# A change to a kernel

A Trainium2 kernel in raw Bass. Each change is traced through the code before it is run; then its result is given, and at the end why.

## The inputs

From the reference program:

~~~python
D_MODEL = 1024
BATCH = 1
SEQ = 1024
DEPTH = 2
DEC_BATCH = 8
DEC_SEQ = 1
PAST_LEN = 1024
PAGE_SIZE = 128
N_A = DEPTH // 2
N_B = DEPTH - N_A
M_HEADS = 4
M_DK = 128
M_DV = 256
M_CHUNK = 64
M_IN = 2 * M_HEADS * M_DK + 2 * M_HEADS * M_DV + 2 * M_HEADS
D_FF = 2816
CONV_W = 3
MLA_HEADS = 16
Q_LORA = 384
KV_LORA = 256
QK_NOPE = 64
QK_ROPE = 32
V_HEAD = 64
ROPE_THETA = 10000.0
Q_BLOCK = 128
ATT_SCALE = (QK_NOPE + QK_ROPE) ** -0.5
EPS = 1e-6
kernel_name = 'yoco_mlstm_mla_convffn_adaln_step'
~~~

## The kernel

This version passes the check below. Parts that the changes do not touch are left out, as marked.

~~~python
from contextlib import ExitStack, contextmanager
import concourse.bass as bass
from concourse import mybir
F32 = mybir.dt.float32
F32R = mybir.dt.float32r
I32 = mybir.dt.int32
ALU = mybir.AluOpType
ACT = mybir.ActivationFunctionType
AX = mybir.AxisListType
P = 128
D = 1024
KT = D // P
SEQ = 1024
NS = 8
NT = SEQ + NS
CH = NT // 3
NC9 = NS + 1
HEADS = 4
# ... lines 19 to 21 left out
EPS = 1e-6
MH = 16
KVL = 256
QL = 384
ATT_SCALE = float(64 + 32) ** -0.5
BIG = 1e30
SH1, SC1, GT1, SH2, SC2, GT2 = 0, 8, 16, 24, 32, 40
# ... lines 29 to 35 stand in the diff
FF_UNITS = 3 * NF
U_DKV = U_FF0 + FF_UNITS
U_DQ = U_DKV + 3
U_PAIR = U_DQ + 3
UPP = 6
U_FF1 = U_PAIR + 4 * UPP
NU = U_FF1 + FF_UNITS
T_N0 = 0
T_GATES = 1
T_COLS = 2
T_HEAD, TPH = 3, 22
T_N1 = T_HEAD + HEADS * TPH
T_FF0 = T_N1 + 1
TPF = 12
FF_FILLS = 4 + 10 * TPF + 8
T_N2 = T_FF0 + FF_FILLS
T_DKV = T_N2 + 1
T_CKN = T_DKV + 3
T_DQ = T_CKN + 1
T_QN = T_DQ + 3
T_PAIR, TPP, TP1 = T_QN + 1, 50, 21
T_SAMP = T_PAIR + 4 * TPP
TPS = 4
T_N3 = T_SAMP + NS * TPS
T_FF1 = T_N3 + 1
T_N4 = T_FF1 + FF_FILLS
# ... lines 62 to 65 left out
        self.eng, self.sem, self.base, self.k, self.i, self.per = eng, sem, 0, 0, None, 0
    def done(self, ins):
        ins.then_inc(self.sem, 1)
        self.k += 1
    def sync(self):
        at = self.base + self.k
        self.eng.wait_ge(self.sem, at if self.i is None else self.i * self.per + at)
    def link(self, ins):
        self.done(ins)
        self.sync()
# ... lines 76 to 78 left out
        self.k, self.per = 0, per
# ... lines 80 to 88 left out
def program(nc, t, ctx):
    def sb(name, shape, dt=F32, scope=ctx):
        return scope.enter_context(nc.sbuf_tensor(name, shape, dt))
    def sem(name):
        return ctx.enter_context(nc.semaphore(name))
    ps = ctx.enter_context(nc.psum_tensor("ps", [P, 8, 512], F32))
# ... lines 95 to 98 left out
    def flat(T, n, off=0):
        o = 1536 * (T % 2) + off
        return psf[:, o:o + n]
    START, LIMIT = 16512, 229344
    class Region:
        def __init__(self, at):
            self.at = at
        def __call__(self, name, shape, dt=F32):
            n = 4
            for d in shape[1:]:
                n *= d
            n = (n + 31) // 32 * 32
            out = nc.alloc_sbuf_tensor_at(name, shape, dt, offset=self.at)
            self.at += n
            assert self.at <= LIMIT, (name, self.at, LIMIT)
            return out
    R = Region(START)
# ... lines 116 to 119 left out
    araw = [R(f"ada_raw{j}", [P, KT, P]) for j in range(2)]
    mod = R("mod", [P, NMOD, NC9])
    b_ada = R("b_ada", [P, NMOD])
    sc = R("silu_c", [P, KT, NC9])
    amul = R("norm_mul", [P, KT, NC9])
    gn = R("norm_gain", [P, 6, KT])
    gf = R("final_gain", [P, KT])
# ... lines 127 to 133 stand in the diff
    hnh_m, hnl_m = R("hn_head_m", [P, KT, NT], F32R), R("hn_rest_m", [P, KT, NT], F32R)
    o_nbuf = R.at
# ... lines 136 to 139 left out
    R.at = o_pair
    oh, ol = R("o_head", [P, 2, NT], F32R), R("o_rest", [P, 2, NT], F32R)
    squares = Region(o_pair)("h_squares", [P, NCK, DV])
    o_hs = R.at
# ... lines 144 to 156 left out
    sd, sh, sq2 = R("s_den", [P, 2, NS]), R("s_h", [P, 2, NS]), R("s_sq", [P, 2, NS])
# ... lines 158 to 164 stand in the diff
    Q = Region(o_hs)
    t3 = Q("gate_cols", [96, SEQ])
    rows = Q("gate_rows", [HEADS, 3, NT])
# ... lines 168 to 181 left out
    B0 = dict(hnh=hnh_m, hnl=hnl_m, acc=acc_m, rstd=rstd_m,
              sq=nbuf_m[:, 0:2048].rearrange("p (j n) -> p j n", j=2),
              xr=nbuf_m[:, 0:2048].rearrange("p (j n) -> p j n", j=2),
              hf=nbuf_m[:, 2048:4096].rearrange("p (j n) -> p j n", j=2))
    R = Region(LIMIT - 2 * 4 * KT * P)
# ... lines 187 to 199 stand in the diff
        d["cw"], d["cwl"] = R(f"conv_w{n}", [P, NF, 4]), R(f"conv_w_now{n}", [P, 2, 4])
        d["cb"], d["cbl"] = R(f"conv_buf{n}", [P, NF, 2, NS]), R(f"conv_buf_now{n}", [P, 2, 2, NS])
        d["co"], d["keep"] = R(f"conv_out{n}", [P, NF, 10]), R(f"conv_keep{n}", [P, 2, 10])
        d["cv"], d["sil"] = nbuf[:, 0:NT], nbuf[:, NT:2 * NT]
# ... lines 204 to 212 stand in the diff
    L["cos"], L["sin"] = R("cos", [P, NT]), R("sin", [P, NT])
# ... lines 214 to 216 left out
    o_L = R.at
    hn_L = [R("hn_head_l", [P, KT, NT], F32R)]
    hn_L.append(R("hn_rest_l", [P, KT, NT], F32R))
# ... lines 220 to 226 stand in the diff
    L["ta0"], L["tb0"] = L["sqt"], nbuf_l[:, 0:NT]
    BL = dict(hnh=hn_L[0], hnl=hn_L[1], acc=acc_l, rstd=rstd_l,
              sq=nbuf_l[:, 0:2048].rearrange("p (j n) -> p j n", j=2),
              xr=nbuf_l[:, 0:2048].rearrange("p (j n) -> p j n", j=2),
# ... lines 231 to 237 stand in the diff
    N["amask"] = R("causal_mask", [P, P])
    N["nm"], N["rs"], N["ri"] = R("neg_max", [P, 2]), R("row_sum", [P, 4]), R("row_inv", [P, 2])
    o_att = R.at
# ... lines 241 to 247 left out
    R = Region(o_att)
# ... lines 249 to 259 left out
    Z["nm"], Z["rs"], Z["ri"] = R("z_neg_max", [MH, 1]), R("z_sum", [MH, 1]), R("z_inv", [MH, 1])
# ... lines 261 to 267 stand in the diff
    x_loaded = sem("x_loaded")
    ones_ready = sem("ones_ready")
# ... lines 270 to 278 left out
    conv_loaded = sem("conv_loaded")
# ... lines 280 to 285 stand in the diff
    full = sem("full")
# ... lines 287 to 296 stand in the diff
    hn_ready = sem("hn_ready")
# ... lines 298 to 351 left out
    a_loaded = [sem("a_loaded0"), sem("a_loaded1")]
    free = [sem("free0"), sem("free1")]
# ... lines 354 to 356 left out
    A = Steps(nc.scalar, act_step)
    def fl(eng, T, i=0, tper=0):
        eng.wait_ge(full, T + 1 + i * tper)
    def ev(eng, T, i=0, tper=0):
        eng.wait_ge(free[T % 2], T // 2 + 1 + i * (tper // 2))
    def take(T, i=0, tper=0):
        if not (isinstance(i, int) and T // 2 + i * (tper // 2) == 0):
            nc.tensor.wait_ge(free[T % 2], T // 2 + i * (tper // 2))
    def load_unit(u, i=0, per=0, n=KT):
        if not (isinstance(i, int) and u + i * per < 2):
            nc.sync.wait_ge(w_split, u - 1 + i * per)
        at = u + i * per
        nc.sync.dma_start(raw[u % 2][:, 0:n, :], t["w_units"][bass.ds(at, 1), :, 0:n, :]
                          .rearrange("a p k c -> p (a k) c")).then_inc(w_loaded[u % 2], 16)
    def split_unit(u, i, per, free_fill, tper, n=KT):
# ... lines 372 to 375 left out
        pool.tensor_tensor(hi[s][:, 0:n, :], raw[u % 2][:, 0:n, :],
                           ones[:, :].unsqueeze(1).to_broadcast([P, n, P]), ALU.mult).then_inc(w_head, 1)
        pool.wait_ge(w_head, u + 1 + i * per)
        pool.tensor_tensor(lo[s][:, 0:n, :], raw[u % 2][:, 0:n, :], hi[s][:, 0:n, :].bitcast(F32),
                           ALU.subtract).then_inc(w_split, 1)
    def ring(u):
        return (u % 2) if u < U_FF0 else (u - U_FF0) % 3
    def load_ada(u, i=0, per=0):
        if not (isinstance(i, int) and u + i * per < 2):
            nc.sync.wait_ge(a_used, u - 1 + i * per)
# ... lines 386 to 408 stand in the diff
            for c, (a, b) in enumerate(cols):
                mm = nc.tensor.matmul(out(c), w, v[:, a:b], start=(first and p_ == 0),
# ... lines 411 to 413 left out
    def pe_up(u, i, per, T, tper, xh, xl, wait_k=None):
        pe, s = nc.tensor, ring(u + per)
        pe.wait_ge(w_split, u + 1 + i * per)
        take(T, i, tper)
        for kt in range(KT):
            if wait_k is not None:
                pe.wait_ge(hn_ready, wait_k + kt)
# ... lines 421 to 431 left out
    def dve_add_down(T, i, tper, gate, tmp):
        dve = nc.vector
        for m in range(KT):
# ... lines 435 to 441 left out
            dve.scalar_tensor_tensor(x[:, m, 2 * CH:SEQ], v[:, 2, 0:SEQ - 2 * CH], g,
                                     x[:, m, 2 * CH:SEQ], ALU.mult, ALU.add).then_inc(x_done, 1)
            dve.tensor_tensor(tmp[:, m, :], v[:, 2, SEQ - 2 * CH:CH], mod[:, gate + m, 1:NC9],
                              ALU.mult).then_inc(free[(T + m) % 2], 1)
        ev(dve, T + KT - 1, i, tper)
        dve.tensor_tensor(x[:, :, SEQ:NT], x[:, :, SEQ:NT], tmp[:, :, :], ALU.add)\
           .then_inc(x_done, 1)
    def act_squares(n, x_final, B):
# ... lines 450 to 456 stand in the diff
        x_final(KT)
        act.activation(nsm[:, :, :], x[:, :, SEQ:NT], ACT.Square).then_inc(sq_ready, 1)
    def x_in(k):
# ... lines 460 to 528 stand in the diff
                                  hnh[:, k - 1, 0:SEQ].bitcast(F32), ALU.subtract)\
                   .then_inc(hn_ready, 1)
    def act_norm_out(n, shift_tile, B, used=None):
# ... lines 532 to 534 left out
        for k in range(KT):
            act.wait_ge(xr_ready, 8 * n + k + 1)
            if k >= 2:
                act.wait_ge(hn_ready, 9 * n + k)
            act.activation(B["hf"][:, k % 2, :], B["xr"][:, k % 2, :], ACT.Identity,
                           bias=mod[:, shift_tile + k, 0:1], scale=amul[:, k, 0:1])\
               .then_inc(xr_used, 1)
            act.wait_ge(xr_used, 8 * n + k + 1)
            act.activation(B["hnh"][:, k, 0:SEQ], B["hf"][:, k % 2, :], ACT.Copy).then_inc(hf_ready, 1)
    def ff_units():
# ... lines 545 to 566 stand in the diff
            split_unit(U + k, 0, 0, last if k < 3 else T, 0)
        with nc.gpsimd.Fori(1, 11) as i:
            for k in range(6):
# ... lines 570 to 576 stand in the diff
            for g in range(2):
# ... lines 578 to 584 stand in the diff
            pe_down([U2, U2 + 1], i, per, T2, tper, [(hh[:, f, :], hl[:, f, :]) for f in range(2)])
        with pe.Fori(1, 11) as i:
# ... lines 587 to 594 stand in the diff
    def conv_tile(S_dve, F, f, i, T, tper, hbase):
# ... lines 596 to 604 left out
        S_dve.done(dve.tensor_copy(F["keep"][:, f, 0:2], a[:, SEQ:SEQ + 2]))
        S_dve.link(dve.tensor_copy(F["keep"][:, f, 2:10], a[:, 2 + SEQ:]))
# ... lines 607 to 612 left out
        dve.scalar_tensor_tensor(cv[:, SEQ:NT], F["cbl"][:, f, 0, :], w(0), cv[:, SEQ:NT],
                                 ALU.mult, ALU.add).then_inc(cv_ready, 1)
        fl(dve, T + 1, i, tper)
        dve.wait_ge(sil_ready, hbase + 2 * i + f + 1)
        dve.tensor_tensor(ht[:, f, :].rearrange("p (c n) -> p c n", n=CH),
                          si[:, :].rearrange("p (c n) -> p c n", n=CH), slot(T + 1),
                          ALU.mult).then_inc(free[(T + 1) % 2], 1)
    def rest_of_h(F, f, i, hbase):
        nc.vector.wait_ge(hh_ready, hbase + 2 * i + f + 1)
        nc.vector.tensor_tensor(F["hl"][:, f, :], F["htmp"][:, f, :], F["hh"][:, f, :].bitcast(F32),
                                ALU.subtract).then_inc(h_ready, 1)
    def dve_ffn(S, n, layer, T, F, gate, ada):
        dve = nc.vector
# ... lines 626 to 647 stand in the diff
    def act_ffn(n, layer, T, F):
# ... lines 649 to 671 left out
    def sp_mlstm(M):
# ... lines 673 to 697 left out
        def units(h, ks):
            for k in ks:
# ... lines 700 to 711 stand in the diff
        rest_of_head(0)
        with sp.Fori(1, HEADS) as h:
# ... lines 714 to 719 left out
        sp.wait_ge(head_free, HEADS)
        head_outs(HEADS - 1)
        sp.wait_ge(head_out, 64 * HEADS)
# ... lines 723 to 787 left out
    def pe_mlstm(M):
        pe = nc.tensor
        hnh, hnl = M["hnh"], M["hnl"]
# ... lines 791 to 795 left out
        mm.then_inc(full, 1)
        qT, kT, vT, va, p_, wk, qw, ca, hs = (M[n] for n in ("qT", "kT", "vT", "va", "p", "wk", "qw", "caug", "hs"))
        ck = lambda a, c: a[:, c * P:(c + 1) * P]
        with pe.Fori(0, HEADS) as h:
# ... lines 800 to 805 stand in the diff
                for c in range(NCK):
                    mm = pe.transpose(flat(T(k), P, c * P), ck(src, c), ident[:, :])
                mm.then_inc(full, 1)
# ... lines 809 to 812 left out
            mm.then_inc(full, 1)
            take(T(8), h, TPH)
# ... lines 815 to 820 stand in the diff
                    bb = 4 * g + b
                    mm = pe.matmul(flat(T(8), DV, b * DV), ident[0:NS, bb:bb + 1].to_broadcast([NS, P]),
# ... lines 823 to 836 left out
            mm.then_inc(full, 1)
# ... lines 838 to 845 stand in the diff
                pe.matmul(H, ck(p_, c), va[:, c, :], start=True, stop=False)
                pe.wait_ge(c_upd, 1 + c + 8 * h)
                pe.matmul(flat(T(9), DV + 1, 1024), wk[:, c, :], va[:, c, :], start=True, stop=True)\
# ... lines 849 to 857 stand in the diff
# ... lines 858 to 860 left out
                mm.then_inc(full, 1)
# ... lines 862 to 864 left out
    def act_mlstm(M):
        act = nc.scalar
        act_rows(M)
        with A.loop(0, HEADS, M["act_per"]) as h:
# ... lines 869 to 880 left out
            for c in range(NCK):
                ins = act.activation(M["wk"][:, c, :], flat(T(4), P, c * P), ACT.Copy,
                                     scale=M["colh"][:, 1, c:c + 1])
# ... lines 884 to 917 left out
    def dve_mlstm(S, M):
# ... lines 919 to 921 left out
        with S.loop(0, HEADS, M["dve_per"]) as h:
# ... lines 923 to 944 left out
            for j in range(2):
                fl(dve, T(5 + j), h, TPH)
                dve.tensor_copy(M["va"][:, :, j * P:(j + 1) * P],
                                flat(T(5 + j), SEQ).rearrange("p (c n) -> p c n", n=P))\
                   .then_inc(free[T(5 + j) % 2], 1)
            fl(dve, T(7), h, TPH)
            dve.wait_ge(decay_ready, 1 + h)
            dve.tensor_tensor(M["p"][:, :], flat(T(7), SEQ), M["dm"][:, :, :].rearrange("p c n -> p (c n)"),
# ... lines 953 to 958 stand in the diff
# ... lines 959 to 978 left out
            fl(dve, T(8), h, TPH)
            dve.tensor_scalar(M["sv"][:, 0, :], flat(T(8), NS, 1024 + 64), 1.0 / DV, EPS, ALU.mult, ALU.add)\
# ... lines 981 to 987 stand in the diff
# ... lines 988 to 992 left out
# ... lines 993 to 999 stand in the diff
            S.link(dve.reciprocal(hd[:, 1, :], hd[:, 0, :]))
# ... lines 1001 to 1008 left out
            dve.tensor_tensor(hs[:, :, 0:DV], hs[:, :, 0:DV],
                              hd[:, 0, :].unsqueeze(2).to_broadcast([P, NCK, DV]), ALU.mult)\
# ... lines 1011 to 1016 stand in the diff
# ... lines 1017 to 1019 left out
                dve.scalar_tensor_tensor(of[:, j, 0:SEQ], flat(T(12 + j), SEQ), M["ghl"][:, j:j + 1],
                                         M["so"][:, j, 0:SEQ], ALU.mult, ALU.mult)\
                   .then_inc(free[T(12 + j) % 2], 1)
# ... lines 1023 to 1025 left out
            for j in range(2):
                dve.wait_ge(oh_ready, j + 1 + 2 * h)
# ... lines 1028 to 1033 stand in the diff
    NG = len(GROUPS)
    def pool_mla():
# ... lines 1036 to 1040 left out
        used = [2, 3, 23, 24, 49, 49]
# ... lines 1042 to 1045 left out
    def sp_mla():
# ... lines 1047 to 1050 left out
        with nc.sync.Fori(0, 4) as i:
            for k in range(UPP):
                load_unit(U_PAIR + k, i, UPP, 2 if k in (1, 3) else KT)
# ... lines 1054 to 1069 stand in the diff
        if tiles == 3:
# ... lines 1071 to 1078 stand in the diff
        for k in range(tiles):
            dve.wait_ge(lat_head, first + k + 1)
# ... lines 1081 to 1093 stand in the diff
    def dve_latent(S, B, L):
        dve = nc.vector
        T = T_DKV + 2
# ... lines 1097 to 1100 left out
        dve.tensor_tensor(c3(tb[64:96, :]), slot(T)[96:128], c3(sin[96:128, :]), ALU.mult)\
           .then_inc(free[T % 2], 1)
        ev(dve, T)
# ... lines 1104 to 1115 stand in the diff
        ckh, ckl, cqh, cql = L["ckh"], L["ckl"], L["cqh"], L["cql"]
# ... lines 1117 to 1421 left out
    def dve_samples(S, Z, L, N):
# ... lines 1423 to 1460 left out
            S.done(dve.tensor_copy(Z["at"][r, :, :], v[r, :, e, :]))
        S.sync()
        dve.sem_inc(z_dve, 1)
        dve.wait_ge(a_used, NMOD + KT)
        S.link(dve.tensor_tensor(nsm[:, :, :], ps[:, 6, 0:KT * NS].rearrange("p (k b) -> p k b", b=NS),
                                 mod[:, MODL + GT1:MODL + GT1 + KT, 1:NC9], ALU.mult))
        dve.tensor_tensor(x[:, :, SEQ:NT], x[:, :, SEQ:NT], nsm[:, :, :], ALU.add).then_inc(x_done, 1)
    block = ctx.enter_context(nc.Block())
    @block.sync
    def _(sp):
        for dst, name in ((sc, "c"), (b_ada, "b_ada"), (gn, "gains"), (ident, "ident"), (cmask, "cmask"),
                          (reset, "reset"), (gf, "g_final"), (gh, "g_head"), (bg, "b_gates"), (m0, "state_m")):
# ... lines 1473 to 1482 stand in the diff
                sp_mla()
# ... lines 1484 to 1490 stand in the diff
            if l == 0:
# ... lines 1492 to 1498 left out
        sp.wait_ge(out_done, 16 * 8)
# ... lines 1500 to 1529 stand in the diff
        act.dma_start(N["amask"][:, :], t["amask"]).then_inc(tables_in, 16)
        act.wait_ge(out_done, 16 * 6)
# ... lines 1532 to 1577 stand in the diff
        dve.wait_ge(tables_in, 48)
# ... lines 1579 to 1591 stand in the diff
# ... lines 1592 to 1594 left out
def kernel(**a):
# ... lines 1596 to 1601 left out
    tr = _np.transpose
    def up(w):
        return tr(w.reshape(8, 128, -1, 128), (2, 1, 0, 3))
# ... lines 1605 to 1612 left out
    units = [up(wg)]
# ... lines 1614 to 1632 left out
    w_o = down(a["w_o"][0])
    for i in range(4):
        for pp in range(2):
# ... lines 1636 to 1643 left out
            uv[0, :, 0:2] = tr(wuv[:, :, hs].reshape(2, 128, 128), (1, 0, 2))
# ... lines 1645 to 1651 stand in the diff
    row = _np.arange(128)
# ... lines 1653 to 1705 left out
~~~

## The check

Each version is built for the chip and then run in the instruction-level simulator with its race detector on. The run must end, and the outputs must be finite and agree with the reference within bounds. A version can fail by a data race, a semaphore race, a deadlock, NaN or inf, wrong values, a read of memory that it has not written, or a refusal by the build. The simulator fills memory that was never written with NaN and refuses most reads of bytes that still belong to an earlier tile.

## Change 1, to the kernel above

~~~diff
--- before.py
+++ after.py
@@ -29,7 +29,8 @@
 MODL = 48
 SHKV, SCKV = 96, 104
 NMOD = 112
-ADA_HEAD, ADA_FF = 6, 6
+G_HEAD, GPH = 4, 3
+G_FF = G_HEAD + GPH * HEADS
 U_GATES = 0
 U_HEAD, UPH = 1, 8
 U_FF0 = U_HEAD + HEADS * UPH
@@ -127,7 +128,7 @@
     ident = R("ident", [P, P])
     ones = R("ones", [P, P])
     nsm = R("norm_samples", [P, KT, NS])
-    var, dev, inv = R("var", [P, 9]), R("dev", [P, 9]), R("inv", [P, 9])
+    eps = R("eps", [P, 1])
     tmp = R("x_samples_add", [P, KT, NS])
     BASE = R.at
     R = Region(BASE)
@@ -158,7 +159,8 @@
     sv, hv, hd = R("s_var", [P, 2, NS]), R("h_var", [P, 3, NCK]), R("h_den", [P, 2, NCK])
     gh, ghl = R("g_head", [P, HEADS, 2]), R("g_head_now", [P, 2])
     bg, m0, mp = R("b_gates", [HEADS, 2]), R("m_old", [HEADS, NS]), R("m_prev", [HEADS, NCK])
-    acc_m = Region(o_hs)("norm_acc_m", [P, 1152])
+    ada_rows = [R("ada_rows_m", [NC9, 2, 512])]
+    acc_m = Region(o_hs)("norm_acc_m", [P, NT])
     rstd_m = Region(o_bc)("rstd_m", [P, NT])
     Q = Region(o_pair)
     g_, li, lf, m_ = (Q(n, [HEADS, NT]) for n in ("gate_g", "gate_li", "gate_lf", "gate_m"))
@@ -187,13 +189,14 @@
     hi.append(R("w_hi2", [P, KT, P], F32R))
     lo.append(R("w_lo2", [P, KT, P], F32R))
     TOP = LIMIT - 2 * 4 * KT * P
+    ada_rows.append(Region(TOP - 4096)("ada_rows_f", [NC9, 2, 512]))
     def ffn_buffers(n):
         R = Region(BASE)
         d = {}
         d["hnh"], d["hnl"] = R(f"hn_head_f{n}", [P, KT, NT], F32R), R(f"hn_rest_f{n}", [P, KT, NT], F32R)
         nbuf = R(f"norm_buf_f{n}", [P, 4096])
         d["hh"], d["hl"] = R(f"h_head{n}", [P, 2, NT], F32R), R(f"h_rest{n}", [P, 2, NT], F32R)
-        d["acc"] = R(f"norm_acc_f{n}", [P, 1152])
+        d["acc"] = R(f"norm_acc_f{n}", [P, NT])
         d["aext"] = R(f"a_ext{n}", [P, 2, 2 + NT])
         d["rstd"] = R(f"rstd_f{n}", [P, NT])
         d["htmp"] = R(f"h_tmp{n}", [P, 2, NT])
@@ -204,9 +207,11 @@
         d["sq"] = d["xr"] = nbuf[:, 0:2048].rearrange("p (j n) -> p j n", j=2)
         d["hf"] = nbuf[:, 2048:4096].rearrange("p (j n) -> p j n", j=2)
         d["tmp"] = tmp
-        assert R.at <= TOP
+        assert R.at <= TOP - 4096
         return d
     F0, F1 = ffn_buffers(0), ffn_buffers(1)
+    R = Region(BASE)
+    B1 = dict(F0, sq=R("norm_squares_f0", [P, 2, SEQ]), acc=R("norm_sum_f0", [P, NT]))
     R = Region(BASE)
     L = {}
     L["ckh"], L["ckl"] = R("ck_head", [P, 2, NT], F32R), R("ck_rest", [P, 2, NT], F32R)
@@ -220,7 +225,7 @@
     nbuf_l = R("norm_buf_l", [P, 4 * NT])
     L["ckr"] = R("ck_raw", [P, 2, NT])
     L["sqt"] = nbuf_l[:, 3 * NT:4 * NT]
-    acc_l = R("norm_acc_l", [P, 1152])
+    acc_l = R("norm_acc_l", [P, NT])
     rstd_l = R("rstd_l", [P, NT])
     assert R.at <= TOP, (R.at, TOP)
     L["cqr"] = nbuf_l[:, 0:3 * NT].rearrange("p (j n) -> p j n", j=3)
@@ -231,7 +236,7 @@
               hf=nbuf_l[:, 2048:4096].rearrange("p (j n) -> p j n", j=2))
     R = Region(o_L)
     sq_l = R("norm_squares_l", [P, 2, SEQ])
-    B2 = dict(BL, sq=sq_l, acc=R("norm_sum_l", [P, 1152]))
+    B2 = dict(BL, sq=sq_l, acc=R("norm_sum_l", [P, NT]))
     R = Region(o_L)
     L["cqh"], L["cql"] = R("cq_head", [P, 3, NT], F32R), R("cq_rest", [P, 3, NT], F32R)
     N = dict(qsn=qsn, qsp=qsp, act_per=PER["act_n"], dve_per=PER["dve_n"])
@@ -261,7 +266,7 @@
     Z["ol"], Z["olT"] = R("o_latent", [MH, KVL]), R("o_latent_turned", [P, 2, MH, NS])
     Z["at"] = R("att_samples", [P, KT, NS])
     Z["dve_per"] = PER["dve_z"]
-    B3 = dict(F1, sq=R("norm_squares_f1", [P, 2, SEQ]))
+    B3 = dict(F1, sq=R("norm_squares_f1", [P, 2, SEQ]), acc=Region(BASE)("norm_sum_f1", [P, NT]))
     assert R.at <= TOP, (R.at, TOP)
     yb = Region(BASE)("y_tiles", [P, KT, NT])
     s_const = sem("s_const")
@@ -280,6 +285,8 @@
     w_split = sem("w_split")
     w_head = sem("w_head")
     a_used = sem("a_used")
+    a_rows = sem("a_rows")
+    a_turned = sem("a_turned")
     a_free = sem("a_free")
     act_step = sem("act_step")
     dve_step = sem("dve_step")
@@ -287,10 +294,6 @@
     sq_ready = sem("sq_ready")
     sq_used = sem("sq_used")
     ss_ready = sem("ss_ready")
-    ss_full = sem("ss_full")
-    var_ready = sem("var_ready")
-    dev_ready = sem("dev_ready")
-    inv_ready = sem("inv_ready")
     xr_ready = sem("xr_ready")
     xr_used = sem("xr_used")
     hf_ready = sem("hf_ready")
@@ -386,23 +389,34 @@
         at = u + i * per
         nc.sync.dma_start(araw[u % 2][:, :, :], t["ada_units"][bass.ds(at, 1)]
                           .rearrange("a p k c -> p (a k) c")).then_inc(a_loaded[u % 2], 16)
-    def pe_ada(u, n, i=0, per=0, batch=0, bper=0):
+    def pe_ada_units(g, parts, bank, i=0, per=0, before=None):
         pe = nc.tensor
-        if not (isinstance(i, int) and batch + i * bper == 0):
-            pe.wait_ge(a_free, batch + i * bper)
-        for k in range(n):
-            pe.wait_ge(a_loaded[(u + k) % 2], ((u + k) // 2 + 1) * 16 + i * (per // 2 * 16))
-            for kt in range(KT):
-                mm = pe.matmul(ps[:, 6, k * NC9:(k + 1) * NC9], araw[(u + k) % 2][:, kt, :],
-                               sc[:, kt, :], start=(kt == 0), stop=(kt == KT - 1))
+        if 0 in parts and before is not None:
+            pe.wait_ge(a_free, before + i * per)
+        for a in parts:
+            pe.wait_ge(a_loaded[a % 2], (2 * g + a // 2 + 1) * 16 + i * (per * 32))
+            for k in range(2):
+                mm = pe.matmul(ps[0:NC9, bank, :], sc[:, 2 * a + k, :],
+                               araw[a % 2][:, 4 * k:4 * k + 4, :].rearrange("p q c -> p (q c)"),
+                               start=(a + k == 0), stop=(a + k == 4 and a == 3))
             mm.then_inc(a_used, 1)
-    def dve_ada(u, n, i=0, per=0):
+    def dve_ada_rows(g, bank, i=0, per=0):
+        nc.vector.wait_ge(a_used, 4 * g + 4 + i * (per * 4))
+        nc.vector.tensor_copy(ada_rows[g >= G_FF - 1][:, bank - 6, :], ps[0:NC9, bank, :]).then_inc(a_rows, 1)
+    def pe_ada_turn(g, bank, i=0, per=0):
+        pe = nc.tensor
+        pe.wait_ge(a_rows, g + 1 + i * per)
+        for k in range(4):
+            mm = pe.matmul(ps[:, bank, k * NC9:(k + 1) * NC9], ada_rows[g >= G_FF - 1][:, bank - 6, k * P:(k + 1) * P],
+                           ident[0:NC9, 0:NC9], start=True, stop=True)
+        mm.then_inc(a_turned, 1)
+    def dve_ada(g, bank, i=0, per=0):
         dve = nc.vector
-        dve.wait_ge(a_used, u + n + i * per)
-        at = u + i * per
-        dve.tensor_tensor(mod[:, bass.ds(at, n), :],
-                          ps[:, 6, 0:n * NC9].rearrange("p (n c) -> p n c", c=NC9),
-                          b_ada[:, bass.ds(at, n)].unsqueeze(2).to_broadcast([P, n, NC9]),
+        dve.wait_ge(a_turned, g + 1 + i * per)
+        at = 4 * g + i * (4 * per)
+        dve.tensor_tensor(mod[:, bass.ds(at, 4), :],
+                          ps[:, bank, 0:4 * NC9].rearrange("p (n c) -> p n c", c=NC9),
+                          b_ada[:, bass.ds(at, 4)].unsqueeze(2).to_broadcast([P, 4, NC9]),
                           ALU.add).then_inc(a_free, 1)
     def products(out, wh, wl, xh, xl, cols, first, last):
         for p_, (w, v) in enumerate(((wh, xh), (wh, xl), (wl, xh))):
@@ -450,7 +464,7 @@
         act = nc.scalar
         for k in range(KT):
             x_final(k)
-            used = 7 * n + (0 if k < 2 else max(1, k - 2))
+            used = 6 * n + (0 if k < 2 else max(1, k - 2))
             if used:
                 act.wait_ge(sq_used, used)
             act.activation(B["sq"][:, k % 2, :], x[:, k, 0:SEQ], ACT.Square).then_inc(sq_ready, 1)
@@ -460,69 +474,62 @@
         nc.scalar.wait_ge(x_loaded, 16 * KT)
     def x_added(xd):
         return lambda k: nc.scalar.wait_ge(x_done, xd + k + 1)
-    def dve_sum_squares(n, B):
-        dve = nc.vector
-        acc, sq = B["acc"], B["sq"]
-        dve.memset(acc[:, NT:], 0.0)
-        for k in range(1, KT):
-            dve.wait_ge(sq_ready, 9 * n + k + 1)
+    def pool_sum_squares(n, B):
+        pool, acc, sq = nc.gpsimd, B["acc"], B["sq"]
+        for k in range(1, KT - 1):
+            pool.wait_ge(sq_ready, 9 * n + k + 1)
             if k > 1:
-                dve.wait_ge(sq_used, 7 * n + k - 1)
-            dve.tensor_tensor(acc[:, 0:SEQ], sq[:, 0, :] if k == 1 else acc[:, 0:SEQ], sq[:, k % 2, :],
-                              ALU.add).then_inc(sq_used, 1)
-        dve.wait_ge(sq_ready, 9 * n + 9)
-        dve.tensor_reduce(acc[:, SEQ:NT], nsm[:, :, :].rearrange("p k s -> p s k"), AX.X, ALU.add)\
-           .then_inc(ss_ready, 1)
-    def pe_inverse(r, T, B):
+                pool.wait_ge(sq_used, 6 * n + k - 1)
+            pool.tensor_tensor(acc[:, 0:SEQ], sq[:, 0, :] if k == 1 else acc[:, 0:SEQ], sq[:, k % 2, :],
+                               ALU.add).then_inc(sq_used, 1)
+    def dve_sum_samples(n, B):
+        nc.vector.wait_ge(sq_ready, 9 * n + 9)
+        nc.vector.tensor_reduce(B["acc"][:, SEQ:NT], nsm[:, :, :].rearrange("p k s -> p s k"),
+                                AX.X, ALU.add).then_inc(ss_ready, 1)
+    SUMS = [(0, 512), (512, SEQ), (SEQ, NT)]
+    def pe_total(n, r, T, B):
         pe = nc.tensor
+        pe.wait_ge(sq_used, 6 * n + 6)
+        take(T)
+        for a, b in SUMS[:2]:
+            pe.matmul(flat(T, b - a, a), ones[:, :], B["acc"][:, a:b], start=True, stop=False)
+        pe.wait_ge(sq_ready, 9 * n + 8)
+        for a, b in SUMS[:2]:
+            pe.matmul(flat(T, b - a, a), ones[:, :], B["sq"][:, 1, a:b], start=False, stop=True)
         pe.wait_ge(ss_ready, r + 1)
-        for j in range(9):
-            mm = pe.matmul(ps[:, 7, j:j + 1], B["acc"][:, j * P:(j + 1) * P], ones[:, 0:1],
-                           start=True, stop=True)
-        mm.then_inc(ss_full, 1)
-        pe.wait_ge(inv_ready, r + 1)
-        take(T)
-        for j in range(9):
-            w = P if j < 8 else NS
-            mm = pe.matmul(flat(T, w, j * P), inv[:, j:j + 1].to_broadcast([P, P]), ident[:, 0:w],
-                           start=True, stop=True)
-        mm.then_inc(full, 1)
-    def dve_inverse(r, width):
-        dve = nc.vector
-        dve.wait_ge(ss_full, r + 1)
-        dve.tensor_scalar(var[:, :], ps[:, 7, 0:9], 1.0 / width, EPS, ALU.mult, ALU.add)\
-           .then_inc(var_ready, 1)
-        dve.wait_ge(dev_ready, r + 1)
-        dve.reciprocal(inv[:, :], dev[:, :]).then_inc(inv_ready, 1)
-    def act_inverse(r, T, dst):
+        pe.matmul(flat(T, NS, SEQ), ones[:, :], B["acc"][:, SEQ:NT], start=True, stop=True)\
+          .then_inc(full, 1)
+    def act_std(T, width, dst):
         act = nc.scalar
-        act.wait_ge(var_ready, r + 1)
-        act.activation(dev[:, :], var[:, :], ACT.Sqrt).then_inc(dev_ready, 1)
         fl(act, T)
-        act.activation(dst, flat(T, NT), ACT.Copy).then_inc(free[T % 2], 1)
-    def dve_norm_out(n, T, gain, scale_tile, shift_tile, B, S, used=None):
+        act.activation(dst, flat(T, NT), ACT.Sqrt, scale=1.0 / width, bias=eps[:, 0:1])\
+           .then_inc(free[T % 2], 1)
+    def dve_norm_out(n, T, gain, scale_tile, shift_tile, B, S, used=None, keep=False):
         dve = nc.vector
         hnh, hnl, xr, hf, rstd = B["hnh"], B["hnl"], B["xr"], B["hf"], B["rstd"]
         S.done(dve.scalar_tensor_tensor(amul[:, :, :], mod[:, scale_tile:scale_tile + KT, :], 1.0,
                                         gn[:, gain, :].unsqueeze(2).to_broadcast([P, KT, NC9]),
                                         ALU.add, ALU.mult))
-        ev(dve, T)
-        S.link(dve.tensor_tensor(nsm[:, :, :], x[:, :, SEQ:NT],
-                                 rstd[:, SEQ:NT].unsqueeze(1).to_broadcast([P, KT, NS]), ALU.mult))
-        S.link(dve.tensor_tensor(nsm[:, :, :], nsm[:, :, :], amul[:, :, 1:NC9], ALU.mult))
-        S.link(dve.tensor_tensor(nsm[:, :, :], nsm[:, :, :], mod[:, shift_tile:shift_tile + KT, 1:NC9],
-                                 ALU.add))
-        if used is not None:
-            fl(dve, used)
-        S.link(dve.tensor_copy(hnh[:, :, SEQ:NT], nsm[:, :, :]))
-        dve.tensor_tensor(hnl[:, :, SEQ:NT], nsm[:, :, :], hnh[:, :, SEQ:NT].bitcast(F32),
-                          ALU.subtract).then_inc(hn_ready, 1)
+        if not keep:
+            ev(dve, T)
+            S.link(dve.reciprocal(rstd[:, :], rstd[:, :]))
         for k in range(KT + 1):
             if k < KT:
                 if k >= 2 or n:
                     dve.wait_ge(xr_used, 8 * n + max(0, k - 1))
                 dve.tensor_tensor(xr[:, k % 2, :], x[:, k, 0:SEQ], rstd[:, 0:SEQ], ALU.mult)\
                    .then_inc(xr_ready, 1)
+            if k == 1:
+                S.link(dve.tensor_tensor(nsm[:, :, :], x[:, :, SEQ:NT],
+                                         rstd[:, SEQ:NT].unsqueeze(1).to_broadcast([P, KT, NS]), ALU.mult))
+                S.link(dve.tensor_tensor(nsm[:, :, :], nsm[:, :, :], amul[:, :, 1:NC9], ALU.mult))
+                S.link(dve.tensor_tensor(nsm[:, :, :], nsm[:, :, :],
+                                         mod[:, shift_tile:shift_tile + KT, 1:NC9], ALU.add))
+                if used is not None:
+                    fl(dve, used)
+                S.link(dve.tensor_copy(hnh[:, :, SEQ:NT], nsm[:, :, :]))
+                dve.tensor_tensor(hnl[:, :, SEQ:NT], nsm[:, :, :], hnh[:, :, SEQ:NT].bitcast(F32),
+                                  ALU.subtract).then_inc(hn_ready, 1)
             if k:
                 dve.wait_ge(hf_ready, 8 * n + k)
                 dve.tensor_tensor(hnl[:, k - 1, 0:SEQ], hf[:, (k - 1) % 2, :],
@@ -545,22 +552,26 @@
         fills = [0, 1, 2, 3] + [4, 5, 13, 13, 14, 15]
         return fills
     def sp_ffn(U, ada, l, F):
-        def loads(u, a, i, units, adas):
-            for k in units:
-                load_unit(u + k, i, 6)
+        def adas(u, i=0):
             if ada is not None:
-                for k in adas:
-                    load_ada(a + k, i, 6)
-        A = ada if ada is not None else 0
-        loads(U, A, 0, range(2), range(2))
-        nc.sync.wait_ge(ss_ready, (2, 6)[l])
+                for k in range(4):
+                    load_ada(u + k, i, 4)
+        for k in range(2):
+            load_unit(U + k)
+        fl(nc.sync, (T_N1, T_N3)[l])
         nc.sync.dma_start(F["cw"][:, :, :], t["conv_w"][l]).then_inc(conv_loaded, 16)
         nc.sync.dma_start(F["cb"][:, :, :, :], t["state_conv"][l]).then_inc(conv_loaded, 16)
-        loads(U, A, 0, range(2, 4), range(2, 4))
+        for k in range(2, 4):
+            load_unit(U + k)
+        if ada is not None:
+            for g in range(2):
+                adas(4 * (ada + g))
         with nc.sync.Fori(1, 11) as i:
-            loads(U + 4 - 6, A + 4 - 6, i, range(2), range(2))
-            loads(U + 4 - 6, A + 4 - 6, i, range(2, 6), range(2, 6))
-        loads(U + 64, 0, 0, range(2), ())
+            for k in range(6):
+                load_unit(U + 4 - 6 + k, i, 6)
+            adas(4 * (ada + 2 - 1) if ada is not None else 0, i)
+        for k in range(2):
+            load_unit(U + 64 + k)
     def pool_ffn(U, T, last):
         fills = ff_units()
         for k in range(4):
@@ -570,7 +581,7 @@
                 split_unit(U + 4 + k - 6, i, 6, T + fills[4 + k - 3] - 12, 12)
         for k in range(2):
             split_unit(U + 64 + k, 0, 0, T + 9 * 12 + fills[4 + k + 3], 0)
-    def pe_ffn(n, U, T, F, ada, batch):
+    def pe_ffn(n, U, T, F, ada):
         pe = nc.tensor
         hnh, hnl, hh, hl = F["hnh"], F["hnl"], F["hh"], F["hl"]
         for f in range(2):
@@ -578,7 +589,10 @@
                 pe_up(U + 2 * f + g, 0, 0, T + 2 * f + g, 0, hnh, hnl,
                       9 * n + 2 if f + g == 0 else None)
         if ada is not None:
-            pe_ada(ada, 4, 0, 0, batch)
+            for g in range(2):
+                pe_ada_units(ada + g, range(4), 6 + g, before=ada if g == 0 else None)
+            for g in range(2):
+                pe_ada_turn(ada + g, 6 + g)
         base = 22 * (1 if n > 2 else 0)
         def down(i, per, tper, U2, T2):
             pe.wait_ge(h_ready, base + 2 * i)
@@ -587,8 +601,10 @@
             for g in range(2):
                 pe_up(U + 4 + g - 6, i, 6, T + 4 + g - 12, 12, hnh, hnl)
             if ada is not None:
-                pe_ada(ada + 4 - 6, 6, i, 6, batch, 1)
+                pe_ada_units(ada + 2 - 1, range(4), 6, i, 1, ada + 2 - 1)
             down(i, 6, 12, U + 6 - 6, T + 6 - 12)
+            if ada is not None:
+                pe_ada_turn(ada + 2 - 1, 6, i, 1)
             for g in range(2):
                 pe_up(U + 8 + g - 6, i, 6, T + 14 + g - 12, 12, hnh, hnl)
         down(11, 0, 0, U + 64, T + 4 + 120)
@@ -626,22 +642,30 @@
         hbase = 22 * layer
         dve.wait_ge(conv_loaded, 32 * (layer + 1))
         dve.memset(F["aext"][:, :, 0:2], 0.0).then_inc(aext_zero, 1)
-        def round_(i, per, tper, T2, A2, an, first):
+        def round_(i, tper, T2, first):
             S.done(dve.tensor_copy(F["cwl"][:, :, :], F["cw"][:, bass.ds(2 * i, 2), :]))
             S.link(dve.tensor_copy(F["cbl"][:, :, :, :], F["cb"][:, bass.ds(2 * i, 2), :, :]))
             conv_tile(S, F, 0, i, T2, tper, hbase)
-            if ada is not None:
-                dve_ada(A2, an, i, per)
+            if ada is not None and first:
+                for g in range(2):
+                    dve_ada_rows(ada + g, 6 + g)
+            elif ada is not None:
+                dve_ada_rows(ada + 2 - 1, 6, i, 1)
             if not first:
                 dve_add_down(T2 + 2, i, tper, gate, F["tmp"])
+            if ada is not None and first:
+                for g in range(2):
+                    dve_ada(ada + g, 6 + g)
+            elif ada is not None:
+                dve_ada(ada + 2 - 1, 6, i, 1)
             rest_of_h(F, 0, i, hbase)
             conv_tile(S, F, 1, i, T2 + (2 if first else 10), tper, hbase)
             S.done(dve.tensor_copy(F["co"][:, bass.ds(2 * i, 2), :], F["keep"][:, :, :]))
             rest_of_h(F, 1, i, hbase)
-        round_(0, 0, 0, T, ada, 4, True)
+        round_(0, 0, T, True)
         per = 2 + 14 + 1
         with S.loop(1, 11, per) as i:
-            round_(i, 6, 12, T + 4 - 12, None if ada is None else ada + 4 - 6, 6, False)
+            round_(i, 12, T + 4 - 12, False)
         dve_add_down(T + 124, 0, 0, gate, F["tmp"])
         S.sync()
         dve.sem_inc(co_ready, 1)
@@ -700,12 +724,12 @@
                 load_unit(U_HEAD + k, h, UPH)
         def ada(h, ks):
             for k in ks:
-                load_ada(24 + k, h, ADA_HEAD)
+                load_ada(4 * G_HEAD + k, h, 4 * GPH)
         def rest_of_head(h):
             units(h, range(2, 4))
             ada(h, range(2))
             units(h, range(4, 6))
-            ada(h, range(2, ADA_HEAD))
+            ada(h, range(2, 4 * GPH))
             units(h, range(6, 8))
         head_loads(0)
         units(0, range(2))
@@ -800,6 +824,7 @@
             T = lambda k: T_HEAD + k
             for k in range(4):
                 pe_up(U_HEAD + k, h, UPH, T(k), TPH, hnh, hnl)
+            pe_ada_units(G_HEAD, range(2), 6, h, GPH, G_HEAD)
             for k, src in ((4, kT[:, :]), (5, vT[:, 0, :]), (6, vT[:, 1, :])):
                 ev(pe, T(k - 3), h, TPH)
                 take(T(k), h, TPH)
@@ -815,6 +840,7 @@
             for j in range(2):
                 mm = pe.transpose(flat(T(8), P, 1024 + j * P)[0:NS], vT[:, j, SEQ:NT], ident[:, :])
             mm.then_inc(samp_pe, 1)
+            pe_ada_units(G_HEAD, range(2, 4), 6, h, GPH)
             for g in range(2):
                 pe.wait_ge(samp_dve, 1 + g + 5 * h)
                 for b in range(4):
@@ -838,8 +864,13 @@
             for k in (4, 5, 6, 7):
                 ev(pe, T(k), h, TPH)
             pe.wait_ge(qw_ready, 1 + h)
+            pe_ada_turn(G_HEAD, 6, h, GPH)
             take(T(9), h, TPH)
             for c in range(NCK):
+                if c == 4:
+                    pe_ada_turn(G_HEAD + 1, 7, h, GPH)
+                pe_ada_units(G_HEAD + 1 + c // 4, [c % 4], 7 - c // 4, h, GPH,
+                             G_HEAD + c // 4)
                 if c >= 2:
                     pe.wait_ge(h_free, c - 1 + 8 * h)
                 H = flat(T(9), DV + 1, 512 * (c % 2))
@@ -849,9 +880,10 @@
                   .then_inc(c_full, 1)
                 mm = pe.matmul(H, ck(qw, c), ca[:, :], start=False, stop=True)
                 mm.then_inc(full if c == NCK - 1 else h_full, 1)
-            pe_ada(24, ADA_HEAD, h, ADA_HEAD, 3, 1)
             for k in (4, 5):
                 pe_up(U_HEAD + k, h, UPH, T(k + 6), TPH, hnh, hnl)
+                if k == 4:
+                    pe_ada_turn(G_HEAD + 2, 6, h, GPH)
             for j in range(2):
                 take(T(12 + j), h, TPH)
                 if j == 0:
@@ -953,6 +985,7 @@
                               ALU.mult).then_inc(free[T(7) % 2], 1)
             dve.wait_ge(samp_pe, 1 + 4 * h)
             dve.tensor_copy(M["vs"][:, :], flat(T(8), DV, 1024)[0:NS]).then_inc(samp_dve, 1)
+            dve_ada_rows(G_HEAD, 6, h, GPH)
             dve.wait_ge(cs_scaled, 1 + h)
             for g in range(2):
                 dve.wait_ge(samp_pe, 2 + g + 4 * h)
@@ -981,7 +1014,12 @@
                .then_inc(samp_var, 1)
             dve.wait_ge(samp_dev, 1 + h)
             dve.reciprocal(sd[:, 1, :], M["sv"][:, 1, :]).then_inc(free[T(8) % 2], 1)
+            dve_ada(G_HEAD, 6, h, GPH)
             for c in range(NCK):
+                if c == 4:
+                    dve_ada_rows(G_HEAD + 1, 7, h, GPH)
+                if c == 5:
+                    dve_ada(G_HEAD + 1, 7, h, GPH)
                 dve.wait_ge(c_full, c + 1 + 8 * h)
                 dve.wait_ge(c_upd, c + 1 + 8 * h)
                 if c < NCK - 1:
@@ -993,7 +1031,7 @@
                 dve.scalar_tensor_tensor(caug[:, :], caug[:, :], w, flat(T(9), DV + 1, 1024),
                                          ALU.mult, ALU.add)\
                    .then_inc(c_upd if c < NCK - 1 else free[T(9) % 2], 1)
-            dve_ada(24, ADA_HEAD, h, ADA_HEAD)
+            dve_ada_rows(G_HEAD + 2, 6, h, GPH)
             hs, hd, hv = M["hs"], M["hd"], M["hv"]
             S.link(dve.scalar_tensor_tensor(hd[:, 0, :], hs[:, :, DV], -1.0, hs[:, :, DV], ALU.mult, ALU.max))
             S.link(dve.tensor_tensor(hd[:, 0, :], hd[:, 0, :], colh[:, 2, :], ALU.max))
@@ -1011,6 +1049,7 @@
                .then_inc(hs_ready, 1)
             S.link(dve.tensor_tensor(sh[:, :, :], sh[:, :, :], sd[:, 1:2, :].to_broadcast([P, 2, NS]), ALU.mult))
             S.link(dve.tensor_copy(M["ghl"][:, :], M["gh"][:, bass.ds(h, 1), :]))
+            dve_ada(G_HEAD + 2, 6, h, GPH)
             ev(dve, T(11), h, TPH)
             for j in range(2):
                 of = M["of"]
@@ -1028,6 +1067,7 @@
                 dve.tensor_tensor(M["ol"][:, j, :], M["of"][:, j, :], M["oh"][:, j, :].bitcast(F32),
                                   ALU.subtract).then_inc(hho_ready, 1)
             dve.sem_inc(head_free, 1)
+            dve.wait_ge(a_free, G_HEAD + GPH + h * GPH)
             dve_add_down(T(14), h, TPH, GT1, M["tmp"])
     HALVES = [(0, 512), (512, 1024)]
     GROUPS = [(n, k0, min(4, n % 8 + 1 - k0)) for n in range(16) for k0 in range(0, n % 8 + 1, 4)]
@@ -1054,16 +1094,22 @@
     def pe_latent(B, L):
         for k in range(3):
             pe_up(U_DKV + k, 0, 0, T_DKV + k, 0, B["hnh"], B["hnl"], 9 * 2 + 2 if k == 0 else None)
-        pe_inverse(3, T_CKN, B)
+        pe_latent_total(3, T_CKN, B)
         for k in range(3):
             pe_up(U_DQ + k, 0, 0, T_DQ + k, 0, B["hnh"], B["hnl"], 9 * 3 + 2 if k == 0 else None)
-        pe_inverse(4, T_QN, B)
-    def dve_latent_norm(S, r, T, raw_, tiles, gcol, width, B, xh, xl, first):
+        pe_latent_total(4, T_QN, B)
+    def pe_latent_total(r, T, B):
+        pe = nc.tensor
+        pe.wait_ge(ss_ready, r + 1)
+        take(T)
+        for a, b in SUMS:
+            mm = pe.matmul(flat(T, b - a, a), ones[:, :], B["acc"][:, a:b], start=True, stop=True)
+        mm.then_inc(full, 1)
+    def dve_latent_norm(S, T, raw_, tiles, gcol, B, xh, xl, first):
         dve = nc.vector
         for k in range(tiles):
             ev(dve, T + k)
         acc, two = B["acc"][:, 0:NT], L["sqt"][:, :]
-        S.done(dve.memset(B["acc"][:, NT:], 0.0))
         S.done(dve.tensor_tensor(two, raw_[:, 1, :], raw_[:, 1, :], ALU.mult))
         S.link(dve.tensor_tensor(acc, raw_[:, 0, :], raw_[:, 0, :], ALU.mult))
         S.link(dve.tensor_tensor(acc, acc, two, ALU.add))
@@ -1071,8 +1117,8 @@
             S.link(dve.tensor_tensor(two, raw_[:, 2, :], raw_[:, 2, :], ALU.mult))
             S.link(dve.tensor_tensor(acc, acc, two, ALU.add))
         dve.sem_inc(ss_ready, 1)
-        dve_inverse(r, width)
         ev(dve, T + 3 if tiles == 3 else T_CKN)
+        S.link(dve.reciprocal(acc, acc))
         for k in range(tiles):
             dve.scalar_tensor_tensor(raw_[:, k, :], raw_[:, k, :], gcol(k), acc, ALU.mult, ALU.mult)\
                .then_inc(lat_ready, 1)
@@ -1081,13 +1127,13 @@
             S.done(dve.tensor_tensor(xl[:, k, :], raw_[:, k, :], xh[:, k, :].bitcast(F32), ALU.subtract))
         S.sync()
         dve.sem_inc(lat_split, 1)
-    def act_latent_norm(r, T, raw_, tiles, B, xh, first):
+    def act_latent_norm(T, raw_, tiles, B, xh, first):
         act = nc.scalar
         for k in range(tiles):
             fl(act, T + k)
             act.activation(raw_[:, k, :].rearrange("p (c n) -> p c n", n=CH), slot(T + k), ACT.Copy)\
                .then_inc(free[(T + k) % 2], 1)
-        act_inverse(r, T_QN if tiles == 3 else T_CKN, B["acc"][:, 0:NT])
+        act_std(T_QN if tiles == 3 else T_CKN, KVL if tiles == 2 else QL, B["acc"][:, 0:NT])
         for k in range(tiles):
             act.wait_ge(lat_ready, first + k + 1)
             act.activation(xh[:, k, :], raw_[:, k, :], ACT.Copy).then_inc(lat_head, 1)
@@ -1104,12 +1150,12 @@
         S.sync()
         S.link(dve.tensor_tensor(L["kpr"][64:96, :], ta[64:96, :], tb[64:96, :], ALU.add))
         S.done(dve.tensor_copy(L["kps"][:, :], L["kpr"][64:96, SEQ:NT]))
-        dve_latent_norm(S, 3, T_DKV, L["ckr"], 2, lambda k: gn[:, 5, k:k + 1], KVL, B,
+        dve_latent_norm(S, T_DKV, L["ckr"], 2, lambda k: gn[:, 5, k:k + 1], B,
                         L["ckh"], L["ckl"], 0)
         S.link(dve.tensor_copy(L["cks"][:, :, :], L["ckr"][:, :, SEQ:NT]))
         dve.sem_inc(latent_out, 1)
-        dve_norm_out(3, T_N2, 2, MODL + SC1, MODL + SH1, B, S, T_DKV + 2)
-        dve_latent_norm(S, 4, T_DQ, L["cqr"], 3, lambda k: gn[:, 5, 2 + k:3 + k], QL, B,
+        dve_norm_out(3, T_N2, 2, MODL + SC1, MODL + SH1, B, S, T_DKV + 2, keep=True)
+        dve_latent_norm(S, T_DQ, L["cqr"], 3, lambda k: gn[:, 5, 2 + k:3 + k], B,
                         L["cqh"], L["cql"], 2)
     def pe_attention(L, N):
         pe = nc.tensor
@@ -1473,10 +1519,9 @@
             sp.dma_start(dst[tuple(slice(None) for _ in dst.shape)], t[name]).then_inc(s_const, 16)
         for k in range(KT):
             sp.dma_start(x[:, k, :], t["x"][:, k, :]).then_inc(x_loaded, 16)
-        for u in range(24):
+        load_unit(0)
+        for u in range(4 * G_HEAD):
             load_ada(u)
-            if u == 8:
-                load_unit(0)
         sp_mlstm(M)
         for l, (n, F, U) in enumerate(((1, F0, U_FF0), (4, F1, U_FF1))):
             if l == 1:
@@ -1484,7 +1529,7 @@
                 sp_samples(Z)
                 for m in range(KT):
                     load_ada(NMOD + m)
-            sp_ffn(U, MODL if l == 0 else None, l, F)
+            sp_ffn(U, G_FF if l == 0 else None, l, F)
             sp.wait_ge(co_ready, l + 1)
             sp.dma_start(t["conv_out"][l], F["co"][:, :, :]).then_inc(out_done, 16)
             sp.dma_start(t["conv_prev"][l], F["cb"][:, :, 1, :]).then_inc(out_done, 16)
@@ -1500,30 +1545,36 @@
         sp.wait_ge(head_out, 64 * HEADS)
     @block.gpsimd
     def _(pool):
-        pool.wait_ge(ones_ready, 1)
+        pool.wait_ge(ones_ready, 2)
+        pool_sum_squares(0, B0)
         pool_mlstm()
+        pool_sum_squares(1, B1)
         pool_ffn(U_FF0, T_FF0, T_N1 - 1)
+        pool_sum_squares(2, B2)
         pool_mla()
+        pool_sum_squares(3, B3)
         pool_ffn(U_FF1, T_FF1, T_PAIR + 4 * TPP - 1)
+        pool_sum_squares(4, F1)
     @block.scalar
     def _(act):
         act.wait_ge(s_const, 10 * 16)
+        act.wait_ge(ones_ready, 2)
         act.activation(sc[:, :, :], sc[:, :, :], ACT.Silu).then_inc(silu_ready, 1)
         act_squares(0, x_in, B0)
-        act_inverse(0, T_N0, B0["rstd"][:, :])
+        act_std(T_N0, D, B0["rstd"][:, :])
         act_norm_out(0, SH1, B0)
         act_mlstm(M)
-        act_squares(1, x_added(27), F0)
-        act_inverse(1, T_N1, F0["rstd"][:, :])
+        act_squares(1, x_added(27), B1)
+        act_std(T_N1, D, F0["rstd"][:, :])
         act_norm_out(1, SH2, F0)
         act_ffn(1, 0, T_FF0, F0)
         act_squares(2, x_added(126), B2)
         act.wait_ge(out_done, 16 * 4)
-        act_inverse(2, T_N2, BL["rstd"][:, :])
+        act_std(T_N2, D, BL["rstd"][:, :])
         act_norm_out(2, SHKV, BL)
-        act_latent_norm(3, T_DKV, L["ckr"], 2, BL, L["ckh"], 0)
+        act_latent_norm(T_DKV, L["ckr"], 2, BL, L["ckh"], 0)
         act_norm_out(3, MODL + SH1, BL, T_DKV + 2)
-        act_latent_norm(4, T_DQ, L["cqr"], 3, BL, L["cqh"], 2)
+        act_latent_norm(T_DQ, L["cqr"], 3, BL, L["cqh"], 2)
         act.wait_ge(latent_out, 1)
         act.dma_start(t["ckv_out"], L["ckr"][:, :, :]).then_inc(out_done, 16)
         act.dma_start(t["kpe_out"], L["kpr"][64:96, :]).then_inc(out_done, 16)
@@ -1532,46 +1583,52 @@
         act_attention(N)
         act_samples(Z)
         act_squares(3, lambda k: ev(act, T_PAIR + 42 + k + 3 * TPP) if k < KT else act.wait_ge(x_done, 136), B3)
-        act_inverse(5, T_N3, F1["rstd"][:, :])
+        act_std(T_N3, D, F1["rstd"][:, :])
         act_norm_out(4, MODL + SH2, F1)
         act_ffn(4, 1, T_FF1, F1)
         act_squares(4, x_added(226), F1)
-        act_inverse(6, T_N4, F1["rstd"][:, :])
+        act_std(T_N4, D, F1["rstd"][:, :])
     @block.tensor
     def _(pe):
         pe.wait_ge(s_const, 10 * 16)
-        pe.wait_ge(ones_ready, 1)
+        pe.wait_ge(ones_ready, 2)
         pe.wait_ge(silu_ready, 1)
-        for b in range(3):
-            pe_ada(8 * b, 8, batch=b)
-        pe_inverse(0, T_N0, B0)
+        for g in range(G_HEAD):
+            pe_ada_units(g, range(4), 6 + g % 2, before=g - 1 if g > 1 else None)
+            if g:
+                pe_ada_turn(g - 1, 6 + (g - 1) % 2)
+        pe_ada_turn(G_HEAD - 1, 6 + (G_HEAD - 1) % 2)
+        pe_total(0, 0, T_N0, B0)
         pe_mlstm(M)
-        pe_inverse(1, T_N1, F0)
-        pe_ffn(1, U_FF0, T_FF0, F0, MODL, 7)
-        pe_inverse(2, T_N2, B2)
+        pe_total(1, 1, T_N1, B1)
+        pe_ffn(1, U_FF0, T_FF0, F0, G_FF)
+        pe_total(2, 2, T_N2, B2)
         pe_latent(BL, L)
         pe_attention(L, N)
         pe_samples(Z, L, N)
-        pe_inverse(5, T_N3, F1)
-        pe_ffn(4, U_FF1, T_FF1, F1, None, 0)
-        pe_inverse(6, T_N4, F1)
+        pe_total(3, 5, T_N3, B3)
+        pe_ffn(4, U_FF1, T_FF1, F1, None)
+        pe_total(4, 6, T_N4, F1)
     @block.vector
     def _(dve):
         S = Steps(dve, dve_step)
+        dve.memset(eps[:, :], EPS).then_inc(ones_ready, 1)
         dve.memset(ones[:, :], 1.0).then_inc(ones_ready, 1)
         dve.wait_ge(s_const, 10 * 16)
-        for b in range(3):
-            dve_ada(8 * b, 8)
-        dve_sum_squares(0, B0)
-        dve_inverse(0, D)
+        for g in range(G_HEAD):
+            dve_ada_rows(g, 6 + g % 2)
+            if g:
+                dve_ada(g - 1, 6 + (g - 1) % 2)
+        dve_ada(G_HEAD - 1, 6 + (G_HEAD - 1) % 2)
+        dve.wait_ge(a_free, G_HEAD)
+        dve_sum_samples(0, B0)
         dve_norm_out(0, T_N0, 0, SC1, SH1, B0, S)
         dve_mlstm(S, M)
-        dve_sum_squares(1, F0)
-        dve_inverse(1, D)
+        dve_sum_samples(1, B1)
         dve_norm_out(1, T_N1, 1, SC2, SH2, F0, S)
-        dve_ffn(S, 1, 0, T_FF0, F0, GT2, MODL)
-        dve_sum_squares(2, B2)
-        dve_inverse(2, D)
+        dve_ffn(S, 1, 0, T_FF0, F0, GT2, G_FF)
+        dve.wait_ge(a_free, NMOD // 4)
+        dve_sum_samples(2, B2)
         dve_norm_out(2, T_N2, 4, SCKV, SHKV, BL, S)
         dve.wait_ge(tables_in, 32)
         dve_latent(S, BL, L)
@@ -1579,13 +1636,12 @@
         dve.wait_ge(out_done, 16 * 6)
         dve_attention(S, L, N)
         dve_samples(S, Z, L, N)
-        dve_sum_squares(3, B3)
-        dve_inverse(5, D)
+        dve_sum_samples(3, B3)
         dve_norm_out(4, T_N3, 3, MODL + SC2, MODL + SH2, F1, S)
         dve_ffn(S, 4, 1, T_FF1, F1, MODL + GT2, None)
-        dve_sum_squares(4, F1)
-        dve_inverse(6, D)
+        dve_sum_samples(4, F1)
         ev(dve, T_N4)
+        S.link(dve.reciprocal(F1["rstd"][:, :], F1["rstd"][:, :]))
         for k in range(KT):
             dve.scalar_tensor_tensor(yb[:, k, :], x[:, k, :], gf[:, k:k + 1],
                                      F1["rstd"][:, :], ALU.mult, ALU.mult).then_inc(y_ready, 1)
@@ -1645,7 +1701,9 @@
             units.append(uv)
         units.append(w_o[2 * i:2 * i + 2])
     units += ffn(1)
-    ada = [up(a["w_ada"][0]), up(a["w_ada"][1]), up(a["w_ada_kv"]), up(a["w_o"][0])]
+    def groups(w):
+        return tr(w.reshape(4, 2, 128, -1, 512), (3, 0, 2, 1, 4)).reshape(-1, 128, 8, 128)
+    ada = [groups(a["w_ada"][0]), groups(a["w_ada"][1]), groups(a["w_ada_kv"]), up(a["w_o"][0])]
     pos = _np.arange(1032).astype(f32)
     pos[1024:] = 1024
     freq = (f32(10000.0) ** (-_np.arange(16, dtype=f32) / f32(16))).astype(f32)
~~~

### Trace

1. Hunks, in order.
- Constants: `G_HEAD, GPH = 4, 3`, `G_FF = 16`.
- `var/dev/inv` go and `eps` comes, so BASE moves.
- `ada_rows` gets one buffer in M and one at TOP-4096; `acc` shrinks to NT columns; B1, B2 and B3 change.
- Semaphores: `a_rows` and `a_turned` are new; `ss_full`, `var_ready`, `dev_ready` and `inv_ready` go.
- Ada: four units per group give [9,512] in bank 6 or 7, then a copy to SBUF, a turn and an add.
- Norm: squares are summed on gpsimd, `pe_total` uses ones, `act_std` takes Sqrt, and DVE takes the reciprocal. The sample part moves to k==1; `keep` is added.
- FFN, mLSTM and latent call sites, SP load order, and host `groups`.

2. Space. START 16512; x 33024, raw 8192, hi and lo 16384, taken as the four hidden allocation lines, give 74112. Then araw 8192, mod 4032, b_ada 448, sc and amul 576, gn 192, gf 32, ident and ones 1024, nsm 256, eps 32, tmp 256: BASE = 89152. The F buffers: 66048+16384+16512+4128+8288+4128+8256+2912 = 126656, ending at 215808. The limit is 221152-4096 = 217056, so 1248 bytes remain. The M total cannot be formed (lines 136 to 139 and 144 to 156 are left out).

3. Ada layout. `reshape(4,2,128,-1,512)` turned by (3,0,2,1,4) gives g, a, p, k, c. Unit a, rows 4k..4k+3 hold k's 512 columns, and `sc[:, 2*a+k]` is the matching K tile. The output is [9,512] fp32, exactly one 2 KiB bank. Start is only at a=k=0 and stop at a=3,k=1. The turn has K=9 and gives [128,9] four times, 36 columns, each a complete product. Its start flags clear bits of the bank, not data, as the Trainium skill's PSUM page states. Groups count 12+12+4 = 28 = NMOD/4.

4. Preamble. Does a bank or row slot get reused early? g=2 on bank 6 waits `a_free` 1, which is group 0's add. `rows(2)` overwrites slot 0 after DVE waited `a_turned` 1, so turn 0 has read it. PE at g=1 turns 0 after `a_rows` 1. Nothing cycles. DVE waits `a_free` 4 before reading tiles 0 to 15 of `mod`.

5. Head h=0, groups 4, 5, 6. Parts 0,1 of group 4 follow T(3); parts 2,3 follow `samp_pe`. DVE rows wait `a_used` 20, and PE issues that before its `samp_dve` waits. Turn 4 needs `a_rows` 5, available. DVE's add precedes the chunk loop, so group 6's part 0 at c=4 finds `a_free` 5. Group 5 uses bank 7 at c=0..3; `a_used` reaches 24, DVE copies at its c==4, PE turns at c==4, and DVE adds at c=5. DVE's c=0..3 need only PE chunks issued already. Group 6 ends at c=7 with `a_used` 28; its turn sits after the k==4 up. h=3 shifts all by 9 groups and ends at `a_free` 16. GT1 tiles 16..23 come from groups 4 and 5, before `dve_add_down`, whose wait is 7+3h.

6. Can SP starve that? Before ada parts 2..11 it loads U_HEAD+5, index 6, which needs `w_split` 5, the split of k=3, already required for T(3). Load 16+11 waits `a_used` 26, reached at c=5. Units 6,7 now follow it and serve only the down product. `a_loaded` for g=4,a=2 is (8+1+1)*16 = 160: ten units of that parity, numbers 0..18. Per head 96 = 6*16. Lines 714 to 719 are left out.

7. FFN ada. Groups 16,17 wait `a_free` 16. In the loop g=17+i: i=1 waits `a_free` 18, `a_used` 76, `a_turned` 19 and writes tiles 72..75; i=10 writes 108..111. SP issues six units before the ada loads: U+9 needs `w_split` U+8, so the split of U+7, whose slot needs U+4's fill T+4. PE issues T+4 before the ada units and DVE's conv evacuation comes before rows, so no cycle. DVE waits `a_free` 28 before tiles 96.. are read. `ada_rows[g >= 15]` picks the upper buffer for 16 and 17, the lower for 4..6.

8. Squares. gpsimd handles k=1..6, six increments; ACT k=7 waits 6n+5, when tile 5 has been read from slot 1. PE waits 6n+6 and then `sq_ready` 9n+8 for tile 7 in slot 1. Two 512-column groups accumulate acc plus tile 7 in separate banks, and columns 1024..1031 form a third. gpsimd touches only SBUF, and each acc reread waits on `sq_used`.

9. Relocated sums. B1 is 12320 bytes at BASE over `hn_head_m`, last read by the head ups before T(14); ACT starts at `x_done` 28. `hnh` of F0 is rewritten only after full and `free` of T_N1. B2 keeps its place. B3's acc is 4128 bytes over `ckh`: is it still read? gpsimd writes after `sq_ready`, which ACT signals after `ev` of the last pair's down fills, issued behind the attention products. Whether `pe_samples` reads `ckh` is in left-out lines; printed code keeps `cks` separately for the sample columns. This stays a residue.

10. Norm output. The sample `hn_ready` still precedes tile 0's, since the k==1 block stands before `if k:`. PE's 9n+2+kt therefore holds. `fl(dve, used)` also precedes every hn write on DVE. nsm is overwritten after `ev`, or after norm 2's reads when keep is set.

11. With `keep=True`, amul is only `S.done` before xr tile 0; may ACT read it early? ACT's wait is `xr_ready` 25, set by a later DVE instruction. VectorE is strict FIFO by the skill, but its page warns that the drain is no visibility fence for a following read. Here the reader is another engine behind a later completion increment, at least a 1024-column fp32 operation later. The old code also published its unsignalled `memset(acc[:, NT:])` to PE through later DVE increments. This closes on printed use rather than a stated rule, with a little risk.

12. Latent and rest. `ss_ready` runs 0..6 in the order of `pe_total` r=0,1,2, latent 3,4, then 5,6. acc is written by ACT after full, DVE waits `ev`, and the reciprocal is linked. Widths are KVL and QL. `ones_ready` 2 covers eps and ones for ACT, PE and gpsimd. Added DVE copies, adds and rows use no `Steps` count, so `dve_per` and 17 stay right. SP's `fl(T_N1)` comes after all reads of M, including the last turn.

13. gpsimd order. Sum 1 precedes splits of U_FF0; SP's U+1 load needs only earlier splits, and norm 1 needs no new unit. Sums 2 and 3 follow all splits their x needs.

14. No fault is found. The riskiest new access is B3's acc over `ckh`, closed for attention by `ev(act, T_PAIR + 42 + k + 3 * TPP)`; next is amul under `keep`. A race would be the likeliest miss. The forecast is a pass.

Verdict before the run: it passes the check (chance of passing: 76 in 100).

### Result

The version passed the check.

## Why change 1 passed

A near version read memory that it had not written, or went out of bounds:

~~~text
RuntimeError: Attempt to read data for sbuf tensor norm_acc_f1_137 (id: 94) accessed memory that's potentially conflicting with
  - att_head_178 (line 112, 
~~~

From that version to this one:

~~~diff
--- before.py
+++ after.py
@@ -559,5 +559,5 @@
         for k in range(2):
             load_unit(U + k)
-        nc.sync.wait_ge(ss_ready, (2, 6)[l])
+        fl(nc.sync, (T_N1, T_N3)[l])
         nc.sync.dma_start(F["cw"][:, :, :], t["conv_w"][l]).then_inc(conv_loaded, 16)
         nc.sync.dma_start(F["cb"][:, :, :, :], t["state_conv"][l]).then_inc(conv_loaded, 16)
@@ -1607,5 +1607,5 @@
         pe_attention(L, N)
         pe_samples(Z, L, N)
-        pe_total(3, 5, T_N3, F1)
+        pe_total(3, 5, T_N3, B3)
         pe_ffn(4, U_FF1, T_FF1, F1, None)
         pe_total(4, 6, T_N4, F1)
~~~

The easiest place to break was the norm at `T_N3`, whose sum changes buffer. `B3=dict(F1, ... acc=Region(BASE)("norm_sum_f1", [P, NT]))` moves both `sq` and `acc` off F1's own. Four engines must name that same dictionary. ACT squares with `B3`, and `pool_sum_squares(3, B3)` and `dve_sum_samples(3, B3)` write the sum. The line that keeps it right is `pe_total(3, 5, T_N3, B3)`.

The near version has `F1` there. PE then reads `norm_acc_f1`, which nothing writes before that norm, and the bytes still belong to the attention phase. The message names exactly that read: `norm_acc_f1_137` against `att_head_178`. PE's waits on `sq_used`, `sq_ready` and `ss_ready` cannot help, because they prove that `norm_sum_f1` is ready, not `norm_acc_f1`. The repair also moves SP's wait before the conv loads from `ss_ready` to `fl(nc.sync, (T_N1, T_N3)[l])`; those loads write `cw` and `cb`, so that line does not change which buffer PE reads.

The rule comes from the code and the stated check: a read must name the buffer that was written, and most reads of bytes still held by another tensor are refused. `norm_sum_f1` itself lies at BASE, over `ck_head`. ACT's first square there waits on the last pair's down fills, and gpsimd follows `sq_ready`. The clean run covers the sample reads that are not printed, in the simulator only; a chip was not run.

The trace in hindsight. The forecast was right, but no single step decides it. Step 9 came nearest: it placed B3's `acc` over `ckh` and followed its writer. Neither it nor step 8 matched the dictionary PE reads in `pe_total(3, 5, T_N3, B3)` with the one gpsimd and DVE write, which is where the near version failed. Recounted and right: BASE 89152, 1248 bytes left, 160 and 96 in step 6, 76 and 72..75 in step 7, 12320 in step 9. The pass settles, for the simulator, step 9's doubt about `pe_samples` and step 11's about `amul`. Steps 2, 6 and 9 rested partly on left-out lines.

To carry over. When a change gives one phase a copied buffer dictionary with replaced entries, check that every engine of that phase, the reader included, is passed that copy, since its semaphores do not tell which buffer was filled.
